# A change to a kernel

A Trainium2 kernel in Tile. Each change is traced through the code before it is run; then its result is given, and at the end why.

## The inputs

From the reference program:

~~~python
D_MODEL = 2048
BATCH = 1
SEQ = 128
DEPTH = 2
DEC_BATCH = 1
DEC_SEQ = 128
PAST_LEN = 128
GRID_W = 64
HEAD_DIM = 128
NA_HEADS = 4
GQA_Q_HEADS = 8
GQA_KV_HEADS = 2
GQA_GROUP = GQA_Q_HEADS // GQA_KV_HEADS
DIFF_HEADS = 4
DIFF_QK_DIM = HEAD_DIM // 2
NA_KH = 8
NA_KW = 16
NA_QC = NA_KW
NA_CB = 2 * NA_KW
Q_BLOCK = 128
D_FF = 4 * D_MODEL
ROPE_THETA = 10000.0
EPS = 1e-6
N_MOD = 6
NEG_BIG = -1e30
NA_W = NA_HEADS * HEAD_DIM
GQA_QW = GQA_Q_HEADS * HEAD_DIM
GQA_KVW = GQA_KV_HEADS * HEAD_DIM
DIFF_W = DIFF_HEADS * HEAD_DIM
D_IN = 3 * NA_W + GQA_QW + 2 * GQA_KVW + 3 * DIFF_W
D_MIX = NA_W + GQA_QW + DIFF_W
IN_SPLITS = (NA_W, 2 * NA_W, 3 * NA_W,
             3 * NA_W + GQA_QW,
             3 * NA_W + GQA_QW + GQA_KVW,
             3 * NA_W + GQA_QW + 2 * GQA_KVW,
             3 * NA_W + GQA_QW + 2 * GQA_KVW + DIFF_W,
             3 * NA_W + GQA_QW + 2 * GQA_KVW + 2 * DIFF_W)
kernel_name = "hybrid_diffusion_prefix_trunk_step"
~~~

The reference program's inputs, by name, type and shape:

~~~text
x_prompt: float32 [1, 128, 2048]
x_sample: float32 [1, 128, 2048]
c: float32 [1, 2048]
cache_na_k: float32 [1, 2, 128, 4, 128]
cache_na_v: float32 [1, 2, 128, 4, 128]
cache_gqa_k: float32 [1, 2, 128, 2, 128]
cache_gqa_v: float32 [1, 2, 128, 2, 128]
cache_diff_k: float32 [1, 2, 128, 4, 128]
cache_diff_v: float32 [1, 2, 128, 4, 128]
c_ctx: float32 [2048]
w_ada: float32 [2, 2048, 12288]
b_ada: float32 [2, 12288]
norm_g: float32 [2, 4, 2048]
w_in: float32 [2, 2048, 4608]
w_out: float32 [2, 2048, 2048]
na_rpb: float32 [2, 4, 15, 31]
gqa_q_g: float32 [2, 128]
gqa_k_g: float32 [2, 128]
diff_lam: float32 [2, 4, 64]
diff_g: float32 [2, 128]
w_up: float32 [2, 2048, 8192]
w_down: float32 [2, 8192, 2048]
~~~

## The kernel

This version passes the check below. Parts that the changes do not touch are left out, as marked.

~~~python
import math
from contextlib import ExitStack
import numpy as np
import concourse.bass as bass
import concourse.tile as tile
from concourse import mybir
from concourse._compat import with_exitstack
F32 = mybir.dt.float32
F32R = mybir.dt.float32r
FP8 = mybir.dt.float8e5
AF = mybir.ActivationFunctionType
ALU = mybir.AluOpType
AX = mybir.AxisListType
PSUM = bass.MemoryType.PSUM
DRAM = bass.MemoryType.DRAM
L = 2
D = 2048
P = 128
KT = D // P
EPS = 1e-6
NEG = -1e30
NRAW = 5
NW = 3
NTMP = 3
NB = 4
NACC = 4
TAIL = 4
OPERANDS = ("big", "XT0", "XT1", "XT2", "XT3", "stg", "tmp")
G_A, G_M = [(2, b) for b in range(4)], [(5, b) for b in range(4)]
M_A = [(i, f) for f in range(4) for i in range(2)]
M_M = [(3 + i, f) for f in range(4) for i in range(2)]
DV_BLOCKS = [G_M, M_A + M_M[:4] + G_A[:3] + G_M]
PE_BLOCKS = [M_A[2:] + G_A + M_M, M_M[4:] + G_A[3:]]
C_ID, C_GC, C_GS, C_DC, C_DS, C_MK, C_END = 0, 128, 256, 384, 448, 512, 576
# ... lines 35 to 38 left out
    for half, co, so in ((32, C_GC, C_GS), (16, C_DC, C_DS)):
# ... lines 40 to 53 left out
@with_exitstack
def trunk(ctx: ExitStack, tc: tile.TileContext, I, O):
    nc = tc.nc
    pe, act, dve, pool = nc.tensor, nc.scalar, nc.vector, nc.gpsimd
    lead = ctx.enter_context(tc.tile_pool(name="lead", bufs=1))
    wp = ctx.enter_context(tc.tile_pool(name="wp", bufs=1))
    op = ctx.enter_context(tc.tile_pool(name="op", bufs=1))
    const = ctx.enter_context(tc.tile_pool(name="const", bufs=1))
    sp = ctx.enter_context(tc.tile_pool(name="sp", bufs=1))
    ps = ctx.enter_context(tc.tile_pool(name="ps", bufs=1, space=PSUM))
    dp = ctx.enter_context(tc.tile_pool(name="dp", bufs=1, space=DRAM))
    def sb(shape, tag, bufs=1, dt=F32):
        pl = op if tag in OPERANDS else sp
        return pl.tile(shape, dt, tag=tag, bufs=bufs, name=tag)
    def psm():
        return ps.tile([P, 512], F32, tag="m", bufs=7 - NACC, name="m")
    cs = const.tile([P, C_END], F32, name="cs")
# ... lines 71 to 73 left out
    sT = const.tile([P, KT, 34], F32, name="sT")
    baT = const.tile([P, L, 96], F32, name="baT")
    ngT = lead.tile([P, L, 4, KT], F32, name="ngT")
    hf = const.tile([P, 8], F32, name="hf")
    mods = [[(lead if 4 * l + i < 3 else const).tile([P, KT, 2], F32, name=f"mod{l}_{i}") for i in range(4)]
            for l in range(L)]
    biasB = const.tile([P, 4, P], F32, name="biasB")
    bcs = const.tile([P, 3, P], F32, name="bcs")
    lam = const.tile([P, 1], F32, name="lam")
    ssA = [const.tile([P, 2, 4], F32, name=f"ssA{i}") for i in range(2)]
    st1 = const.tile([P, 16], F32, name="st1")
    def rstd(out, ss, n, width):
        dve.tensor_scalar(out, ss, 1.0 / n, EPS, ALU.mult, ALU.add)
        pool.tensor_tensor(out, out, hf[:, 0:width], ALU.pow)
    def behind(inst, first):
        if first is not None:
            tc.add_manual_dep(inst.ins, first.ins.name,
                              mybir.DependencyInfo(mybir.DependencyClass.NoSync, mybir.DependencyReason.DATA),
                              reason="issue order")
    mark = {"pt": None, "res": None, "xt": None}
    def tr(out, in_):
        pe.transpose(out, in_, ident)
    def startup():
        for s in range(2):
            x[s] = sb([P, D], "big", 5)
            nc.sync.dma_start(x[s], xd[s])
        cT = sb([P, 2, KT], "cT")
        nc.scalar.dma_start(cT, I["cT"])
        nc.scalar.dma_start(cs, I["consts"])
        nc.scalar.dma_start(baT, I["baT"])
        nc.scalar.dma_start(ngT, I["ngT"])
        dve.memset(sT, 0.0)
        dve.memset(hf, -0.5)
        for v in range(2):
            act.activation(sT[:, :, 2 + v], cT[:, v, :], AF.Silu)
    ada_live = {}
    def ada_mm(l, blks, t, kq, raw, half=None):
        w = 512 if half is None else 256
        if (t, kq) == (0, 0):
            ada_live["ps"] = ps.tile([P, 512], F32, tag="ada", bufs=1, name="ada")
        pa = ada_live["ps"]
        end = t == len(blks) - 1 and kq == 3
        for g in range(4):
            pe.matmul(pa[32 * g:32 * g + 32, 0:w], sT[:, 4 * kq + g, 2 - 2 * t:34 - 2 * t], raw[:, g * w:(g + 1) * w],
                      start=((t, kq) == (0, 0)), stop=end, tile_position=(0, 32 * g))
        if end:
            pt = sb([P, 512], "pt")
            mark["pt"] = act.activation(pt[:, 0:w], pa[:, 0:w], AF.Copy)
            fast.append(ada_post(l, blks, pt, 0 if half is None else 2 * half, w // P))
    gates = [const.tile([P, 2, KT], F32, name=f"gate{w}") for w in range(2)]
    made = set()
    gate_d = {}
    def ada_post(l, blks, pt, j0, nj):
        yield
        m = psm()
        for j in range(nj):
            tr(m[:, j * P:(j + 1) * P], pt[:, j * P:(j + 1) * P])
        yield
        nv = 2 * len(blks)
        red = st1[:, 0:nv * nj].rearrange("p (j v) -> p j v", v=nv)
        dve.tensor_reduce(red, m[:, 0:nj * P].rearrange("p (j g c) -> p j c g", g=4, c=32)[:, :, 0:nv, :], AX.X,
                          ALU.add)
        for t, (sec, blk) in enumerate(blks):
            r = red[:, :, 2 * t:2 * t + 2]
            if sec in (2, 5):
                gate_fin(l, sec, blk, r)
            else:
                mod_fin(l, sec, blk, r, j0, nj)
    def mod_fin(l, sec, blk, red, j0=0, nj=4):
        w = 0 if sec < 3 else 1
        is_sc = sec in (1, 4)
        dst = mods[l][2 * w + (0 if is_sc else 1)]
        k0, k1 = 4 * blk + j0, 4 * blk + j0 + nj
# ... lines 147 to 154 left out
    sB = [const.tile([P, D], F32, name=f"sB{v}") for v in range(2)]
    sB_d = dp.tile([2, D], F32, name="silu")
    dv_live = {}
    def load_sb():
        for v in range(2):
            nc.sync.dma_start(sB[v], I["crow"][v:v + 1, :].to_broadcast([P, D]))
        for v in range(2):
            act.activation(sB[v], sB[v], AF.Silu)
            nc.sync.dma_start(sB_d[v:v + 1, :], sB[v][0:1, :])
    def reload_sb():
        for v in range(2):
            nc.sync.dma_start(sB[v], sB_d[v:v + 1, :].to_broadcast([P, D]))
# ... lines 167 to 185 left out
        k0 = 4 * blk
# ... lines 187 to 193 left out
    def gate_rows(l, w):
# ... lines 195 to 200 left out
        gate_d[l, w] = dp.tile([2, D], F32, tag="gd", bufs=2, name="gd")
        nc.sync.dma_start(gate_d[l, w].rearrange("v (k p) -> (v k) p", p=P), t)
    def load_gates(l, w, rows, c):
        for v in range(2):
            nc.sync.dma_start(rows[v][:, c], gate_d[l, w][v:v + 1, c].to_broadcast([P, c.stop - c.start]))
    XT = [None] * 4
    xr = [None, None]
    nt = [None]
    def new_xt():
        for f in range(4):
            XT[f] = sb([P, 4, 2, 256], f"XT{f}", dt=F32R)
    def make_xt(l, w, f, j0=0, j1=4):
        scl, sh = mods[l][2 * w], mods[l][2 * w + 1]
        c, cn = slice(512 * f + P * j0, 512 * f + P * j1), slice(P * j0, P * j1)
        for s in range(2):
            r = xr[s][:, s:s + 1]
            xn, t = nt[0][:, 2 * s], nt[0][:, 2 * s + 1]
            if s == 0:
                dve.tensor_scalar(xn[:, cn], x[s][:, c], r, None, ALU.mult)
            else:
                act.activation(xn[:, cn], x[s][:, c], AF.Copy, scale=r)
            m = psm()
            for j in range(j0, j1):
                tr(m[:, j * P:(j + 1) * P], xn[:, j * P:(j + 1) * P])
            step = 2 if f == 0 else 4
            for j in range(j0, j1):
                k = 4 * f + j
                jc = slice(j * P, (j + 1) * P)
                if s == 0:
                    dve.tensor_scalar(t[:, jc], m[:, jc], scl[:, k, s:s + 1], sh[:, k, s:s + 1], ALU.mult, ALU.add)
                else:
                    act.activation(t[:, jc], m[:, jc], AF.Identity, bias=sh[:, k, s:s + 1], scale=scl[:, k, s:s + 1])
                if (j + 1) % step == 0:
                    i = j + 1 - step
                    tv = t[:, i * P:(j + 1) * P].rearrange("p (j q) -> p j q", j=step)
                    hi = XT[f][:, i:j + 1, 0, s * P:(s + 1) * P]
                    act.activation(hi, tv, AF.Copy)
                    lo = dve.tensor_tensor(XT[f][:, i:j + 1, 1, s * P:(s + 1) * P], tv, hi.bitcast(F32), ALU.subtract)
        mark["xt"] = lo
    def pre_norm_first():
        nt[0] = sb([P, 4, 512], "big", 5)
        for s in range(2):
            r = st2()
            ss2 = st2()
            for n in range(4):
                j = sb([P, 512], "tmp", NTMP)
                act.activation(j, x[s][:, 512 * n:512 * n + 512], AF.Square, accum_out=ss2[:, n:n + 1])
            dve.tensor_reduce(r[:, s:s + 1], ss2[:, 0:4], AX.X, ALU.add)
            rstd(r[:, s:s + 1], r[:, s:s + 1], D, 1)
            xr[s] = r
    def st2():
        return sb([P, 8], "st2", 8)
    def store_x():
        for s in range(2):
            xd[s] = dp.tile([P, D], F32, tag="xd", bufs=4, name="xd")
            nc.sync.dma_start(xd[s], x[s])
    def load_x():
        for s in range(2):
            x[s] = sb([P, D], "stg", 4)
            nc.sync.dma_start(x[s], xd[s])
    def residual(rows, ss, last, s):
        if not last and s == 0:
            nt[0] = sb([P, 4, 512], "big", 5)
        r = st2()
        dve.tensor_reduce(r[:, 0:1], ss[:, s, :], AX.X, ALU.add)
        rstd(r[:, 0:1], r[:, 0:1], D, 1)
        ss2 = st2()
        for n in range(4):
            c = slice(n * 512, (n + 1) * 512)
            u = dve.scalar_tensor_tensor(x[s][:, c], rows[s][:, c], r[:, 0:1], x[s][:, c], ALU.mult, ALU.add)
            if last:
                nc.sync.dma_start(O["yp" if s == 0 else "ys"][:, c], x[s][:, c])
            else:
                q = act.activation(rows[s][:, c], x[s][:, c], AF.Square, accum_out=ss2[:, n:n + 1])
                if s == 1 and n == 2:
                    behind(q, mark["pt"])
        if s == 0:
            mark["res"] = u
        if not last:
            xr[s] = st2()
            dve.tensor_reduce(xr[s][:, s:s + 1], ss2[:, 0:4], AX.X, ALU.add)
            rstd(xr[s][:, s:s + 1], xr[s][:, s:s + 1], D, 1)
    class Group:
        def __init__(self, ntile, nk, lhs, done, seg=None):
            self.n, self.nk, self.lhs, self.done = ntile, nk, lhs, done
            self.segs = [0, nk] if seg is None else seg
            self.acc = None
            self.q = self.cnt = 0
        def run(self, steps):
            if self.acc is None:
                self.acc = [[ps.tile([P, 512], F32, tag="acc", bufs=NACC, name="acc") for _ in range(self.n)]
                            for _ in range(2)]
            q, i0 = self.q, self.cnt - self.segs[self.q]
            seg = self.segs[q + 1] - self.segs[q]
            end = i0 + len(steps) == seg
            for s in range(2):
                for n in range(self.n):
                    a = self.acc[s][n]
                    for i, (kt, wh, wl) in enumerate(steps):
                        first, last = i0 + i == 0, i0 + i == seg - 1
                        c = slice(n * 512, (n + 1) * 512)
                        xh, xl = self.lhs(kt, s, 0), self.lhs(kt, s, 1)
                        pe.matmul(a, xh, wh[:, c], start=first, stop=False)
                        pe.matmul(a, xh, wl[:, c], start=False, stop=False)
                        pe.matmul(a, xl, wh[:, c], start=False, stop=last)
                    if end:
                        self.done(s, n, a, q)
            self.cnt += len(steps)
            if end:
                self.acc = None
                self.q += 1
        def left(self):
            return self.segs[self.q + 1] - self.cnt
    def lhs_of(tiles, base=0):
        def f(kt, s, p):
            k = kt - base
            return tiles[k // 4][:, k % 4, p, s * P:(s + 1) * P]
        return f
# ... lines 319 to 334 left out
    def head_norm(v, heads, g):
# ... lines 336 to 344 left out
        for s in range(2):
            for h in range(heads):
                c = slice(h * P, (h + 1) * P)
                i = s * heads + h
                dve.scalar_tensor_tensor(v[:, s, c], v[:, s, c], r[:, i:i + 1], g, ALU.mult, ALU.mult)
    def transposed(dst, src, n, scale=None):
        m = psm()
        for j in range(n):
# ... lines 353 to 355 left out
        act.activation(dst, mv, AF.Copy, scale=1.0 if scale is None else scale)
    def load_cache(nm, l, w):
        t = sb([P, 512], "ck" if nm.endswith("k") else "cv")
        nc.sync.dma_start(t[:, 0:w], I[nm][l])
        return t
    def split_out(sub, s, m):
        mv = m.rearrange("p (j q) -> p j q", j=4)
        hi = sub[:, :, 0, s * P:(s + 1) * P]
        act.activation(hi, mv, AF.Copy)
        dve.tensor_tensor(sub[:, :, 1, s * P:(s + 1) * P], mv, hi.bitcast(F32), ALU.subtract)
    def softmax_unit(s, qT, kT, vs, sub, bias):
        nch = 1 + s
        keys = P * nch
        wk = sb([P, 2, 4, 256], "big", 5)
# ... lines 370 to 500 left out
            wk = sb([P, 2, 4, 256], "big", 5)
# ... lines 502 to 569 left out
    def layer_consts(l):
        li = 0.8 - 0.6 * math.exp(-0.3 * l)
        for i, nm in enumerate(("qg", "kg", "dg")):
            nc.sync.dma_start(bcs[:, i, :], I[nm][l:l + 1, :].to_broadcast([P, P]))
        dve.tensor_scalar(bcs[:, 2, :], bcs[:, 2, :], 1.0 - li, None, ALU.mult)
        lf = sb([P, 512], "cv")
        nc.sync.dma_start(lf[:, 0:256], I["lam"][l:l + 1, :].to_broadcast([P, 256]))
        lv = lf[:, 0:256].rearrange("p (a b d) -> p a b d", a=2, b=2)
        pv = lf[:, 256:384].rearrange("p (a d) -> p a d", a=2)
        dve.tensor_tensor(pv, lv[:, :, 0, :], lv[:, :, 1, :], ALU.mult)
        r = st2()
        dve.tensor_reduce(r[:, 0:2], pv, AX.X, ALU.add)
        act.activation(r[:, 0:2], r[:, 0:2], AF.Exp)
        dve.tensor_tensor(lam, r[:, 0:1], r[:, 1:2], ALU.subtract)
        dve.tensor_scalar(lam, lam, li, None, ALU.add)
        rz = lf[0:12, 384:511]
        dve.memset(rz, 0.0)
        nc.sync.dma_start(rz[:, 48:79], I["rpb"][l])
        sc = dp.tile([12, 64, 127], F32, tag="rpbz", bufs=1, name="rpbz")
        nc.sync.dma_start(sc, rz.unsqueeze(1).to_broadcast([12, 64, 127]))
        for rq in range(2):
            for rk in range(2):
                row = rk - rq + 1
                b0 = sc[row:row + 1, 0, 63:127]
                src = bass.AP(tensor=b0.tensor, offset=b0.offset, ap=[[126, 64], [3 * 64 * 127, 4], [1, 64]])
                nc.sync.dma_start(biasB[rq * 64:(rq + 1) * 64, :, rk * 64:(rk + 1) * 64], src)
        bv = biasB.rearrange("p h (r c) -> p (h r) c", r=2)
        dve.tensor_tensor(bv, bv, cs[:, C_MK:C_MK + 64].unsqueeze(1).to_broadcast([P, 8, 64]), ALU.add)
    items = []
    fast, slow, dvq, pend = [], [], [], []
    def flush_up():
        while pend:
            f, *a = pend.pop(0)
            f(*a)
    def step_list(lst, n):
        for _ in range(n):
            if not lst:
                return
            try:
                next(lst[0])
            except StopIteration:
                lst.pop(0)
    def drain(g):
        while g in slow or g in fast:
            step_list(fast, 1)
            step_list(slow, 1)
    def call(fn):
        items.append(("call", fn))
    def ada_items(l, blocks):
        o = len(blocks) % 2
        sets = [blocks[:o]] * o + [blocks[i:i + 2] for i in range(o, len(blocks), 2)]
        return [("ada", I["w_ada"][_pe_no(l, b), kq], (l, bs, t, kq))
                for bs in sets for t, b in enumerate(bs) for kq in range(4)]
    def dv_items(l, blocks):
        return [("dv", I["w_adaT"][_dv_no(l, b), j], (l, *b, j)) for b in blocks for j in range(4)]
    def ahead(ada):
        held = []
        def load():
            for i, it in enumerate(ada):
                t = sb([P, 2048], f"XT{i}")
                nc.sync.dma_start(t, it[1])
                held.append(t)
        def use():
            for t, it in zip(held, ada):
                ada_mm(*it[2], t)
                step_list(fast, 1)
        return load, use
    def weave(trunk_items, fill, dv=(), tail=0):
        nt = sum(1 for i in trunk_items if i[0] == "t")
        nf = (len(fill) - tail) // 2 * 2
        t = used = done = 0
        for it in trunk_items:
            items.append(it)
            if it[0] == "t":
                t += 1
                while used < nf and (used + 1) * nt < t * nf:
                    items.extend(fill[used:used + 2])
                    used += 2
                while done < len(dv) and done * nt < t * len(dv):
                    items.append(dv[done])
                    done += 1
        items.extend(fill[used:])
        items.extend(dv[done:])
    def tchunks(src, base, n, grp, kts_of, pre=None):
        out = []
        for c in range(n):
            kts = kts_of(c)
            h = len(kts) // 2
            out.append(("t", src[base + c], grp, (kts[:h], kts[h:]), pre if pre is None else pre(kts)))
        return out
    for l in range(L):
        S = {}
        def stg_done(key, ntile, after=None, S=S, nseg=5 if l == 0 else 1):
            def f(s, n, a, q):
                if key not in S:
                    S[key] = sb([P, 2, ntile, 512], "stg", 4)
                o = S[key][:, s, n, :]
                if q == 0:
                    act.activation(o, a, AF.Copy)
                else:
                    dve.tensor_tensor(o, o, a, ALU.add)
                if s == 1 and n == ntile - 1 and q == nseg - 1 and after is not None:
                    after()
            return f
        def begin(S=S):
            S["oT"] = [sb([P, 4, 2, 256], "big", 5, F32R) for _ in range(4)]
        def start_gqa(S=S, l=l):
            S["g_gqa"] = gqa(l, S["34"], S["56"], S["oT"])
            slow.append(S["g_gqa"])
        def start_diff(S=S, l=l):
            S["g_diff"] = diff(l, S["56"], S["78"], S["oT"])
            slow.append(S["g_diff"])
        def start_na(S=S, l=l):
            S["g_na"] = na(l, S["01"], S["2"], S["oT"])
            slow.append(S["g_na"])
        xl = lhs_of(XT)
        k2 = lambda c: [2 * c, 2 * c + 1]
        k4 = lambda c: [4 * c + i for i in range(4)]
        wi = I["w_in"][l]
        call(new_xt)
        call(begin)
        after = {"34": None, "56": start_gqa, "78": start_diff, "01": None}
        gr = [Group(2, KT, xl, stg_done(key, 2, after[key]), [0, 2, 4, 8, 12, 16] if l == 0 else None) for key in after]
        cG = [tchunks(wi, 8 * i, 8, g, k2) for i, g in enumerate(gr)]
        g2 = Group(1, KT, xl, stg_done("2", 1, start_na, nseg=1))
        c2 = tchunks(wi, 32, 4, g2, k4)
        if l == 0:
            items.insert(0, ("call", startup))
# ... lines 698 to 711 left out
            for f in range(1, 4):
# ... lines 713 to 720 left out
                else:
                    weave(ch, fill[:8])
            weave(c2, fill[8:16])
            rest, fill = [], fill[16:]
        else:
            for f in range(4):
                call(lambda f=f: make_xt(1, 0, f))
            cG[0].insert(3, ("call", store_x))
            cG[0].insert(1, ("call", reload_sb))
            rest = [c for cg in cG for c in cg] + c2
            fill = ada_items(1, M_M[5:])
            dv = dv_items(1, G_A[:3])
        def o_lhs(S=S):
            return lambda kt, s, p: S["oT"][kt // 4][:, kt % 4, p, s * P:(s + 1) * P]
        def need(kts, S=S):
            g = "g_na" if kts[0] < 4 else ("g_gqa" if kts[0] < 12 else "g_diff")
            return lambda: drain(S[g])
        def wout_gates(nh, S=S, l=l):
            def f():
                drain_fast()
                if "rows" not in S:
                    S["rows"] = [sb([P, D], "stg", 4) for _ in range(2)]
                load_gates(l, 0, S["rows"], slice(1024 * nh, 1024 * nh + 1024))
            return f
        def wout_done(nh, S=S, l=l):
            def f(s, n, a, _):
                nt = 2 * nh + n
                c = slice(nt * 512, (nt + 1) * 512)
                j = sb([P, 512], "tmp", NTMP)
                act.activation(j, a, AF.Square, accum_out=ssA[0][:, s, nt:nt + 1])
                dve.tensor_tensor(S["rows"][s][:, c], S["rows"][s][:, c], a, ALU.mult)
                if (nt, s) == (1, 1):
                    load_x()
                if (nt, s) == (3, 0):
                    residual(S["rows"], ssA[0], False, 0)
            return f
        ko = lambda c: [(2 * c + 4) % KT, (2 * c + 5) % KT]
        pre, fill = fill[-4:], fill[:-4]
        load, use = ahead(pre)
        for nh in range(2):
            rest += tchunks(I["w_out"][l], 8 * nh, 8, Group(2, KT, o_lhs(), wout_done(nh)), ko, need)
            rest.insert(-3, ("call", wout_gates(nh)))
            if nh == 0:
                rest.append(("call", load))
        cut = 0 if l == 0 else 40
        nf = (len(fill) - TAIL) * cut // len(rest) // 2 * 2
        if cut:
            weave(rest[:cut], fill[:nf], dv)
        weave(rest[cut:], fill[nf:], tail=TAIL)
        def after_attn(S=S, l=l, use=use):
            mark["tail"] = mark["pt"]
            use()
            drain_dv()
            drain_fast()
            new_xt()
            mark["pt"] = mark["tail"]
            residual(S["rows"], ssA[0], False, 1)
        call(after_attn)
        for f in range(4):
            call(lambda f=f, l=l: make_xt(l, 1, f))
        M = {"a": [None] * 16}
        def up_evict(A, t, s):
            m = psm()
            for j in range(4):
                tr(m[:, j * P:(j + 1) * P], t[:, j * P:(j + 1) * P])
            u = sb([P, 512], "tmp", NTMP)
            act.activation(u, m, AF.Square)
            hi = A[:, :, 0, s * P:(s + 1) * P]
            uv = u.rearrange("p (j q) -> p j q", j=4)
            act.activation(hi, uv, AF.Copy)
            dve.tensor_tensor(A[:, :, 1, s * P:(s + 1) * P], uv, hi.bitcast(F32), ALU.subtract)
        def up_done(g, M=M):
            def f(s, n, a, _):
                if s == 0:
                    M["a"][2 * g + n] = sb([P, 4, 2, 256], "big", 5, F32R)
                t = sb([P, 512], "qT", 2)
                act.activation(t, a, AF.Relu)
                flush_up()
                pend.append((up_evict, M["a"][2 * g + n], t, s))
            return f
        def down_done(q, nh, M=M, l=l):
            def f(s, n, a, _):
                if "rows" not in M:
                    M["rows"] = [sb([P, D], "stg", 4) for _ in range(2)]
                nt = 2 * nh + n
                c = slice(nt * 512, (nt + 1) * 512)
                rw = M["rows"][s]
                if q == 0:
                    act.activation(rw[:, c], a, AF.Copy)
                else:
                    dve.tensor_tensor(rw[:, c], rw[:, c], a, ALU.add)
                if q == 3:
                    drain_fast()
                    j = sb([P, 512], "tmp", NTMP)
                    act.activation(j, rw[:, c], AF.Square, accum_out=ssA[1][:, s, nt:nt + 1])
                    dve.tensor_tensor(rw[:, c], rw[:, c], sB[s][:, c], ALU.mult)
                    if (nt, s) == (3, 0):
                        residual(M["rows"], ssA[1], l == L - 1, 0)
            return f
        if l + 1 < L:
            last = ada_items(1, G_A[3:] + M_M[4:5])
            load, use = ahead(last[4:])
        rest = []
        for q in range(4):
            for g in range(2 * q, 2 * q + 2):
                rest += tchunks(I["w_up"][l], 8 * g, 8, Group(2, KT, xl, up_done(g)), k2)
            for nh in range(2):
                al = lambda kt, s, p, M=M, q=q: M["a"][4 * q + kt // 4][:, kt % 4, p, s * P:(s + 1) * P]
                rest += tchunks(I["w_down"][l], 16 * q + 8 * nh, 8, Group(2, KT, al, down_done(q, nh)), k2)
            if q == 3 and l + 1 < L:
                rest.insert(-8, ("call", load))
        if l + 1 < L:
            rest.insert(1, ("call", load_sb))
            g, m = dv_items(0, G_M), dv_items(1, M_A + M_M[:4])
            dv = [x for i in range(16) for x in m[3 * i:3 * i + 3] + g[i:i + 1]]
            weave(rest[:4], [])
            weave(rest[4:115], [], dv)
            call(lambda: (drain_dv(), drain_fast()))
            items.append(rest[115])
            call(lambda l=l: load_gates(l, 1, sB, slice(0, D)))
            call(lambda l=l: layer_consts(l + 1))
            items.extend(rest[116:])
            items.extend(last[:4])
        else:
            weave(rest[:2], [])
            weave(rest[2:100], [], dv_items(1, G_M))
            call(lambda: (drain_dv(), drain_fast()))
            items.append(rest[100])
            call(lambda l=l: load_gates(l, 1, sB, slice(0, D)))
            items.extend(rest[101:])
        def after_mlp(M=M, l=l, use=use):
            if l + 1 < L:
                mark["tail"] = mark["pt"]
                use()
                mark["pt"] = mark["tail"]
            drain_fast()
            residual(M["rows"], ssA[1], l == L - 1, 1)
        call(after_mlp)
    def drain_dv():
        while dvq:
            step_list(dvq, 1)
    def drain_fast():
        while fast:
            step_list(fast, 1)
    chunks = [it for it in items if it[0] != "call"]
    raws = {}
    state = {"dma": 0, "live": 0, "split": 0, "credit": 0.0}
    subs = [(i, j) for i, it in enumerate(chunks) if it[0] == "t" for j in range(2)]
    sub_no = {}
    for k, v in enumerate(subs):
        sub_no[v] = k
    splits = {}
    def issue():
        while state["dma"] < len(chunks) and state["live"] < NRAW:
            i = state["dma"]
            r = wp.tile([P, 2048], F32, tag="raw", bufs=NRAW, name="raw")
            nc.sync.dma_start(r[:, 0:chunks[i][1].shape[1]], chunks[i][1])
            raws[i] = r
            state["dma"] += 1
            state["live"] += 1
    def split_to(k):
        while state["split"] <= min(k, len(subs) - 1):
            i, j = subs[state["split"]]
            if i not in raws:
                return
            r = raws[i][:, j * 1024:(j + 1) * 1024]
            wh = wp.tile([P, 1024], F32R, tag="wh", bufs=NW, name="wh")
            wl = wp.tile([P, 1024], F32R, tag="wl", bufs=NW, name="wl")
            act.activation(wh, r, AF.Copy)
            behind(dve.tensor_tensor(wl, r, wh.bitcast(F32), ALU.subtract), mark["res"])
            splits[(i, j)] = (wh, wl)
            state["split"] += 1
            if j == 1:
                del raws[i]
                state["live"] -= 1
                issue()
    ci = 0
    for it in items:
        if it[0] == "call":
            it[1]()
            continue
        issue()
# ... lines 903 to 909 left out
            def release():
                state["live"] -= 1
                issue()
# ... lines 913 to 915 left out
        else:
            if it[4] is not None:
                it[4]()
            g, ksub = it[2], it[3]
            w = 512 * g.n
            whole = g.left() == 2 * len(ksub[0])
            steps = []
            for j in range(2):
                split_to(sub_no[(ci, j)] + NW - 1)
                wh, wl = splits.pop((ci, j))
                steps += [(kt, wh[:, i * w:(i + 1) * w], wl[:, i * w:(i + 1) * w]) for i, kt in enumerate(ksub[j])]
                if not whole:
                    g.run(steps)
                    steps = []
                elif j == 1:
                    g.run(steps)
                flush_up()
                step_list(fast, 1)
                step_list(slow, 2)
                state["credit"] += 0.5 + 0.5 * (len(dvq) > 1)
                if state["credit"] >= 1.0:
                    step_list(dvq, 1)
                    state["credit"] -= 1.0
        ci += 1
    drain_fast()
def _pe_no(l, b):
    return PE_BLOCKS[l].index(b) + l * len(PE_BLOCKS[0])
def _dv_no(l, b):
    return DV_BLOCKS[l].index(b) + l * len(DV_BLOCKS[0])
def _f(a):
    return np.ascontiguousarray(a)
def _layout(v):
# ... lines 948 to 958 left out
    for a, b in (("c_na_k", "cache_na_k"), ("c_na_v", "cache_na_v"), ("c_gqa_k", "cache_gqa_k"),
                 ("c_gqa_v", "cache_gqa_v"), ("c_diff_k", "cache_diff_k"), ("c_diff_v", "cache_diff_v")):
        g[a] = _f(v[b].reshape(L, P, -1))
    def tiles(w, kt):
        l, k, n = w.shape
        return w.reshape(l, k // (P * kt), kt, P, n).transpose(0, 1, 3, 2, 4).reshape(l, k // (P * kt), P, kt * n)
# ... lines 965 to 975 left out
    g["w_out"] = _f(np.concatenate([tiles(wo[:, :, o:o + 1024], 2) for o in (0, 1024)], 1))
    g["w_up"] = _f(np.concatenate([tiles(v["w_up"][:, :, o:o + 1024], 2) for o in range(0, 8192, 1024)], 1))
    g["w_down"] = _f(np.concatenate(
        [tiles(v["w_down"][:, k:k + 2048, o:o + 1024], 2) for k in range(0, 8192, 2048) for o in (0, 1024)], 1))
    return g
_OUTS = {"yp": (P, D), "ys": (P, D), "nk": (L, P, 512), "nv": (L, P, 512), "gk": (L, P, 256), "gv": (L, P, 256),
         "dk": (L, P, 512), "dv": (L, P, 512)}
def build(tc, I, O):
    trunk(tc, I, O)
def kernel(**inputs):
# ... lines 986 to 989 left out
    I = {k[:-3]: nc.dram_tensor(k, a.shape, mybir.dt.from_np(a.dtype), kind="ExternalInput").ap()
         for k, a in arrays.items()}
    O = {k: nc.dram_tensor(k + "_out", s, F32, kind="ExternalOutput").ap() for k, s in _OUTS.items()}
# ... lines 993 to 999 left out
~~~

## The check

Each version is built for the chip and then run in the instruction-level simulator with its race detector on. The run must end, and the outputs must be finite and agree with the reference within bounds. A version can fail by a data race, a semaphore race, a deadlock, NaN or inf, wrong values, a read of memory that it has not written, or a refusal by the build. The simulator fills memory that was never written with NaN and refuses most reads of bytes that still belong to an earlier tile. Tile gives a tile its slot at its first write; tiles of one tag take their slots in the order in which the code first writes them, while other ready work may be reordered; a deadlock over slots is found when the kernel is built.

## Change 1, to the kernel above

~~~diff
--- before.py
+++ after.py
@@ -54,7 +54,21 @@
 @with_exitstack
 def trunk(ctx: ExitStack, tc: tile.TileContext, I, O):
     nc = tc.nc
-    pe, act, dve, pool = nc.tensor, nc.scalar, nc.vector, nc.gpsimd
+    mark = {"xt": None, "keep": False}
+    class Engine:
+        def __init__(self, e):
+            self.e = e
+        def __getattr__(self, name):
+            f = getattr(self.e, name)
+            def g(*a, **k):
+                i = f(*a, **k)
+                if mark["keep"]:
+                    tc.keep_in_program_order(i)
+                return i
+            return g
+    pe, act, dve, pool = Engine(nc.tensor), Engine(nc.scalar), Engine(nc.vector), Engine(nc.gpsimd)
+    def keep(on):
+        mark["keep"] = on
     lead = ctx.enter_context(tc.tile_pool(name="lead", bufs=1))
     wp = ctx.enter_context(tc.tile_pool(name="wp", bufs=1))
     op = ctx.enter_context(tc.tile_pool(name="op", bufs=1))
@@ -90,7 +104,6 @@
             tc.add_manual_dep(inst.ins, first.ins.name,
                               mybir.DependencyInfo(mybir.DependencyClass.NoSync, mybir.DependencyReason.DATA),
                               reason="issue order")
-    mark = {"pt": None, "res": None, "xt": None}
     def tr(out, in_):
         pe.transpose(out, in_, ident)
     def startup():
@@ -109,17 +122,25 @@
     ada_live = {}
     def ada_mm(l, blks, t, kq, raw, half=None):
         w = 512 if half is None else 256
-        if (t, kq) == (0, 0):
+        no = ada_live.get("no", 0)
+        if no == 0:
             ada_live["ps"] = ps.tile([P, 512], F32, tag="ada", bufs=1, name="ada")
         pa = ada_live["ps"]
-        end = t == len(blks) - 1 and kq == 3
+        end = no == 4 * len(blks) - 1
+        ada_live["no"] = 0 if end else no + 1
         for g in range(4):
             pe.matmul(pa[32 * g:32 * g + 32, 0:w], sT[:, 4 * kq + g, 2 - 2 * t:34 - 2 * t], raw[:, g * w:(g + 1) * w],
-                      start=((t, kq) == (0, 0)), stop=end, tile_position=(0, 32 * g))
+                      start=(no == 0), stop=end, tile_position=(0, 32 * g))
         if end:
+            ada_live["end"] = (l, blks, 0 if half is None else 2 * half, w)
+            if not mark["keep"]:
+                ada_end()
+    def ada_end():
+        if "end" in ada_live:
+            l, blks, j0, w = ada_live.pop("end")
             pt = sb([P, 512], "pt")
-            mark["pt"] = act.activation(pt[:, 0:w], pa[:, 0:w], AF.Copy)
-            fast.append(ada_post(l, blks, pt, 0 if half is None else 2 * half, w // P))
+            act.activation(pt[:, 0:w], ada_live["ps"][:, 0:w], AF.Copy)
+            fast.append(ada_post(l, blks, pt, j0, w // P))
     gates = [const.tile([P, 2, KT], F32, name=f"gate{w}") for w in range(2)]
     made = set()
     gate_d = {}
@@ -206,37 +227,42 @@
     XT = [None] * 4
     xr = [None, None]
     nt = [None]
-    def new_xt():
-        for f in range(4):
+    def new_xt(fs=range(4)):
+        for f in fs:
             XT[f] = sb([P, 4, 2, 256], f"XT{f}", dt=F32R)
+    def xt_turn(f, s, j0, j1):
+        c, cn = slice(512 * f + P * j0, 512 * f + P * j1), slice(P * j0, P * j1)
+        r = xr[s][:, s:s + 1]
+        xn = nt[0][:, 2 * s]
+        if s == 0:
+            dve.tensor_scalar(xn[:, cn], x[s][:, c], r, None, ALU.mult)
+        else:
+            act.activation(xn[:, cn], x[s][:, c], AF.Copy, scale=r)
+        m = psm()
+        for j in range(j0, j1):
+            tr(m[:, j * P:(j + 1) * P], xn[:, j * P:(j + 1) * P])
+        return m
+    def xt_fin(l, w, f, s, m, j0, j1):
+        scl, sh = mods[l][2 * w], mods[l][2 * w + 1]
+        t = nt[0][:, 2 * s + 1]
+        step = 2 if f == 0 else 4
+        for j in range(j0, j1):
+            k = 4 * f + j
+            jc = slice(j * P, (j + 1) * P)
+            if s == 0:
+                dve.tensor_scalar(t[:, jc], m[:, jc], scl[:, k, s:s + 1], sh[:, k, s:s + 1], ALU.mult, ALU.add)
+            else:
+                act.activation(t[:, jc], m[:, jc], AF.Identity, bias=sh[:, k, s:s + 1], scale=scl[:, k, s:s + 1])
+            if (j + 1) % step == 0:
+                i = j + 1 - step
+                tv = t[:, i * P:(j + 1) * P].rearrange("p (j q) -> p j q", j=step)
+                hi = XT[f][:, i:j + 1, 0, s * P:(s + 1) * P]
+                act.activation(hi, tv, AF.Copy)
+                mark["xt"] = dve.tensor_tensor(XT[f][:, i:j + 1, 1, s * P:(s + 1) * P], tv, hi.bitcast(F32),
+                                               ALU.subtract)
     def make_xt(l, w, f, j0=0, j1=4):
-        scl, sh = mods[l][2 * w], mods[l][2 * w + 1]
-        c, cn = slice(512 * f + P * j0, 512 * f + P * j1), slice(P * j0, P * j1)
         for s in range(2):
-            r = xr[s][:, s:s + 1]
-            xn, t = nt[0][:, 2 * s], nt[0][:, 2 * s + 1]
-            if s == 0:
-                dve.tensor_scalar(xn[:, cn], x[s][:, c], r, None, ALU.mult)
-            else:
-                act.activation(xn[:, cn], x[s][:, c], AF.Copy, scale=r)
-            m = psm()
-            for j in range(j0, j1):
-                tr(m[:, j * P:(j + 1) * P], xn[:, j * P:(j + 1) * P])
-            step = 2 if f == 0 else 4
-            for j in range(j0, j1):
-                k = 4 * f + j
-                jc = slice(j * P, (j + 1) * P)
-                if s == 0:
-                    dve.tensor_scalar(t[:, jc], m[:, jc], scl[:, k, s:s + 1], sh[:, k, s:s + 1], ALU.mult, ALU.add)
-                else:
-                    act.activation(t[:, jc], m[:, jc], AF.Identity, bias=sh[:, k, s:s + 1], scale=scl[:, k, s:s + 1])
-                if (j + 1) % step == 0:
-                    i = j + 1 - step
-                    tv = t[:, i * P:(j + 1) * P].rearrange("p (j q) -> p j q", j=step)
-                    hi = XT[f][:, i:j + 1, 0, s * P:(s + 1) * P]
-                    act.activation(hi, tv, AF.Copy)
-                    lo = dve.tensor_tensor(XT[f][:, i:j + 1, 1, s * P:(s + 1) * P], tv, hi.bitcast(F32), ALU.subtract)
-        mark["xt"] = lo
+            xt_fin(l, w, f, s, xt_turn(f, s, j0, j1), j0, j1)
     def pre_norm_first():
         nt[0] = sb([P, 4, 512], "big", 5)
         for s in range(2):
@@ -258,54 +284,108 @@
         for s in range(2):
             x[s] = sb([P, D], "stg", 4)
             nc.sync.dma_start(x[s], xd[s])
-    def residual(rows, ss, last, s):
-        if not last and s == 0:
-            nt[0] = sb([P, 4, 512], "big", 5)
+    def res_scale(ss, s):
         r = st2()
         dve.tensor_reduce(r[:, 0:1], ss[:, s, :], AX.X, ALU.add)
         rstd(r[:, 0:1], r[:, 0:1], D, 1)
+        return r
+    def res_add(rows, r, s, last):
         ss2 = st2()
         for n in range(4):
             c = slice(n * 512, (n + 1) * 512)
-            u = dve.scalar_tensor_tensor(x[s][:, c], rows[s][:, c], r[:, 0:1], x[s][:, c], ALU.mult, ALU.add)
+            dve.scalar_tensor_tensor(x[s][:, c], rows[s][:, c], r[:, 0:1], x[s][:, c], ALU.mult, ALU.add)
             if last:
                 nc.sync.dma_start(O["yp" if s == 0 else "ys"][:, c], x[s][:, c])
             else:
-                q = act.activation(rows[s][:, c], x[s][:, c], AF.Square, accum_out=ss2[:, n:n + 1])
-                if s == 1 and n == 2:
-                    behind(q, mark["pt"])
-        if s == 0:
-            mark["res"] = u
-        if not last:
-            xr[s] = st2()
-            dve.tensor_reduce(xr[s][:, s:s + 1], ss2[:, 0:4], AX.X, ALU.add)
-            rstd(xr[s][:, s:s + 1], xr[s][:, s:s + 1], D, 1)
+                act.activation(rows[s][:, c], x[s][:, c], AF.Square, accum_out=ss2[:, n:n + 1])
+        return ss2
+    def res_norm(s, ss2):
+        xr[s] = st2()
+        dve.tensor_reduce(xr[s][:, s:s + 1], ss2[:, 0:4], AX.X, ALU.add)
+        rstd(xr[s][:, s:s + 1], xr[s][:, s:s + 1], D, 1)
+    edge = {}
+    def edge_done(rows, ss, s, n, last, mul):
+        if (n, s) == (3, 0):
+            mul()
+            edge["r0"] = res_scale(ss, 0)
+        elif (n, s) == (2, 1):
+            edge["ss2"] = res_add(rows, edge["r0"], 0, last)
+            mul()
+        elif (n, s) == (3, 1):
+            if not last:
+                nt[0] = sb([P, 4, 512], "big", 5)
+                res_norm(0, edge["ss2"])
+            mul()
+            edge["r1"] = res_scale(ss, 1)
+            edge["rows"] = rows
+        else:
+            mul()
+    def edge_turn():
+        new_xt([0])
+        edge["m"] = xt_turn(0, 0, 0, 2)
+    def edge_head(l, w):
+        def f(s, j, part):
+            if (s, j) == (0, 0):
+                part(0, True, True)
+                part(1, True, False)
+                xt_fin(l, w, 0, 0, edge["m"], 0, 2)
+                ss2 = res_add(edge["rows"], edge["r1"], 1, False)
+                part(1, False, True)
+                res_norm(1, ss2)
+            elif (s, j) == (1, 0):
+                xt_fin(l, w, 0, 1, xt_turn(0, 1, 0, 2), 0, 2)
+                edge["m"] = xt_turn(0, 0, 2, 4)
+            elif (s, j) == (1, 1):
+                xt_fin(l, w, 0, 0, edge["m"], 2, 4)
+                xt_fin(l, w, 0, 1, xt_turn(0, 1, 2, 4), 2, 4)
+                part(2, True, True)
+        return f
+    def edge_items(l, w, tail, held, first):
+        use = lambda a, b: call(lambda: held(a, b))
+        use(0, 1)
+        items.extend(tail[:3])
+        call(edge_turn)
+        items.extend(tail[3:])
+        use(1, 4)
+        call(lambda: new_xt([1, 2, 3]))
+        first[2].head = edge_head(l, w)
+        items.append(first)
+        call(ada_end)
+        call(lambda: make_xt(l, w, 1))
+        call(lambda: keep(False))
     class Group:
         def __init__(self, ntile, nk, lhs, done, seg=None):
             self.n, self.nk, self.lhs, self.done = ntile, nk, lhs, done
             self.segs = [0, nk] if seg is None else seg
-            self.acc = None
+            self.acc = self.head = None
             self.q = self.cnt = 0
-        def run(self, steps):
+            self.final = False
+        def run(self, steps, hook=None):
             if self.acc is None:
                 self.acc = [[ps.tile([P, 512], F32, tag="acc", bufs=NACC, name="acc") for _ in range(self.n)]
                             for _ in range(2)]
             q, i0 = self.q, self.cnt - self.segs[self.q]
             seg = self.segs[q + 1] - self.segs[q]
-            end = i0 + len(steps) == seg
+            num = sum(len(st) for st in steps)
+            end = i0 + num == seg
             for s in range(2):
-                for n in range(self.n):
-                    a = self.acc[s][n]
-                    for i, (kt, wh, wl) in enumerate(steps):
-                        first, last = i0 + i == 0, i0 + i == seg - 1
-                        c = slice(n * 512, (n + 1) * 512)
-                        xh, xl = self.lhs(kt, s, 0), self.lhs(kt, s, 1)
-                        pe.matmul(a, xh, wh[:, c], start=first, stop=False)
-                        pe.matmul(a, xh, wl[:, c], start=False, stop=False)
-                        pe.matmul(a, xl, wh[:, c], start=False, stop=last)
-                    if end:
-                        self.done(s, n, a, q)
-            self.cnt += len(steps)
+                i1 = i0
+                for j, st in enumerate(steps):
+                    if hook is not None:
+                        st = hook(s, j)
+                    for n in range(self.n):
+                        a = self.acc[s][n]
+                        for i, (kt, wh, wl) in enumerate(st):
+                            first, last = i1 + i == 0, i1 + i == seg - 1
+                            c = slice(n * 512, (n + 1) * 512)
+                            xh, xl = self.lhs(kt, s, 0), self.lhs(kt, s, 1)
+                            pe.matmul(a, xh, wh[:, c], start=first, stop=False)
+                            pe.matmul(a, xh, wl[:, c], start=False, stop=False)
+                            pe.matmul(a, xl, wh[:, c], start=False, stop=last)
+                        if end and j == len(steps) - 1:
+                            self.done(s, n, a, q)
+                    i1 += len(st)
+            self.cnt += num
             if end:
                 self.acc = None
                 self.q += 1
@@ -629,10 +709,9 @@
                 t = sb([P, 2048], f"XT{i}")
                 nc.sync.dma_start(t, it[1])
                 held.append(t)
-        def use():
-            for t, it in zip(held, ada):
+        def use(a, b):
+            for t, it in list(zip(held, ada))[a:b]:
                 ada_mm(*it[2], t)
-                step_list(fast, 1)
         return load, use
     def weave(trunk_items, fill, dv=(), tail=0):
         nt = sum(1 for i in trunk_items if i[0] == "t")
@@ -686,8 +765,9 @@
         k2 = lambda c: [2 * c, 2 * c + 1]
         k4 = lambda c: [4 * c + i for i in range(4)]
         wi = I["w_in"][l]
-        call(new_xt)
-        call(begin)
+        if l == 0:
+            call(new_xt)
+            call(begin)
         after = {"34": None, "56": start_gqa, "78": start_diff, "01": None}
         gr = [Group(2, KT, xl, stg_done(key, 2, after[key]), [0, 2, 4, 8, 12, 16] if l == 0 else None) for key in after]
         cG = [tchunks(wi, 8 * i, 8, g, k2) for i, g in enumerate(gr)]
@@ -723,10 +803,11 @@
             weave(c2, fill[8:16])
             rest, fill = [], fill[16:]
         else:
-            for f in range(4):
-                call(lambda f=f: make_xt(1, 0, f))
-            cG[0].insert(3, ("call", store_x))
-            cG[0].insert(1, ("call", reload_sb))
+            edge_items(l, 0, *end_mlp, cG[0].pop(0))
+            call(begin)
+            cG[0].insert(2, ("call", store_x))
+            cG[0].insert(1, ("call", lambda: make_xt(1, 0, 3)))
+            cG[0].insert(0, ("call", lambda: (make_xt(1, 0, 2), reload_sb())))
             rest = [c for cg in cG for c in cg] + c2
             fill = ada_items(1, M_M[5:])
             dv = dv_items(1, G_A[:3])
@@ -748,17 +829,18 @@
                 c = slice(nt * 512, (nt + 1) * 512)
                 j = sb([P, 512], "tmp", NTMP)
                 act.activation(j, a, AF.Square, accum_out=ssA[0][:, s, nt:nt + 1])
-                dve.tensor_tensor(S["rows"][s][:, c], S["rows"][s][:, c], a, ALU.mult)
+                mul = lambda: dve.tensor_tensor(S["rows"][s][:, c], S["rows"][s][:, c], a, ALU.mult)
+                edge_done(S["rows"], ssA[0], s, nt, False, mul)
                 if (nt, s) == (1, 1):
                     load_x()
-                if (nt, s) == (3, 0):
-                    residual(S["rows"], ssA[0], False, 0)
             return f
         ko = lambda c: [(2 * c + 4) % KT, (2 * c + 5) % KT]
         pre, fill = fill[-4:], fill[:-4]
         load, use = ahead(pre)
         for nh in range(2):
-            rest += tchunks(I["w_out"][l], 8 * nh, 8, Group(2, KT, o_lhs(), wout_done(nh)), ko, need)
+            go = Group(2, KT, o_lhs(), wout_done(nh))
+            go.final = nh == 1
+            rest += tchunks(I["w_out"][l], 8 * nh, 8, go, ko, need)
             rest.insert(-3, ("call", wout_gates(nh)))
             if nh == 0:
                 rest.append(("call", load))
@@ -766,18 +848,10 @@
         nf = (len(fill) - TAIL) * cut // len(rest) // 2 * 2
         if cut:
             weave(rest[:cut], fill[:nf], dv)
-        weave(rest[cut:], fill[nf:], tail=TAIL)
-        def after_attn(S=S, l=l, use=use):
-            mark["tail"] = mark["pt"]
-            use()
-            drain_dv()
-            drain_fast()
-            new_xt()
-            mark["pt"] = mark["tail"]
-            residual(S["rows"], ssA[0], False, 1)
-        call(after_attn)
-        for f in range(4):
-            call(lambda f=f, l=l: make_xt(l, 1, f))
+        weave(rest[cut:-1], fill[nf:-TAIL])
+        call(lambda: (drain_dv(), drain_fast()))
+        items.append(rest[-1])
+        end_attn = fill[-TAIL:], use
         M = {"a": [None] * 16}
         def up_evict(A, t, s):
             m = psm()
@@ -813,9 +887,8 @@
                     drain_fast()
                     j = sb([P, 512], "tmp", NTMP)
                     act.activation(j, rw[:, c], AF.Square, accum_out=ssA[1][:, s, nt:nt + 1])
-                    dve.tensor_tensor(rw[:, c], rw[:, c], sB[s][:, c], ALU.mult)
-                    if (nt, s) == (3, 0):
-                        residual(M["rows"], ssA[1], l == L - 1, 0)
+                    mul = lambda: dve.tensor_tensor(rw[:, c], rw[:, c], sB[s][:, c], ALU.mult)
+                    edge_done(M["rows"], ssA[1], s, nt, l == L - 1, mul)
             return f
         if l + 1 < L:
             last = ada_items(1, G_A[3:] + M_M[4:5])
@@ -826,36 +899,35 @@
                 rest += tchunks(I["w_up"][l], 8 * g, 8, Group(2, KT, xl, up_done(g)), k2)
             for nh in range(2):
                 al = lambda kt, s, p, M=M, q=q: M["a"][4 * q + kt // 4][:, kt % 4, p, s * P:(s + 1) * P]
-                rest += tchunks(I["w_down"][l], 16 * q + 8 * nh, 8, Group(2, KT, al, down_done(q, nh)), k2)
+                gd = Group(2, KT, al, down_done(q, nh))
+                gd.final = (q, nh) == (3, 1)
+                rest += tchunks(I["w_down"][l], 16 * q + 8 * nh, 8, gd, k2)
             if q == 3 and l + 1 < L:
                 rest.insert(-8, ("call", load))
+        first = rest.pop(0)
+        edge_items(l, 1, *end_attn, first)
+        rest.insert(0, ("call", lambda l=l: make_xt(l, 1, 2)))
+        rest.insert(2, ("call", lambda l=l: (drain_fast(), make_xt(l, 1, 3))))
         if l + 1 < L:
             rest.insert(1, ("call", load_sb))
             g, m = dv_items(0, G_M), dv_items(1, M_A + M_M[:4])
             dv = [x for i in range(16) for x in m[3 * i:3 * i + 3] + g[i:i + 1]]
-            weave(rest[:4], [])
-            weave(rest[4:115], [], dv)
+            weave(rest[:6], [])
+            weave(rest[6:117], [], dv)
             call(lambda: (drain_dv(), drain_fast()))
-            items.append(rest[115])
+            items.append(rest[117])
             call(lambda l=l: load_gates(l, 1, sB, slice(0, D)))
             call(lambda l=l: layer_consts(l + 1))
-            items.extend(rest[116:])
-            items.extend(last[:4])
+            items.extend(rest[118:])
+            end_mlp = last[:4], use
         else:
-            weave(rest[:2], [])
-            weave(rest[2:100], [], dv_items(1, G_M))
+            weave(rest[:4], [])
+            weave(rest[4:102], [], dv_items(1, G_M))
             call(lambda: (drain_dv(), drain_fast()))
-            items.append(rest[100])
+            items.append(rest[102])
             call(lambda l=l: load_gates(l, 1, sB, slice(0, D)))
-            items.extend(rest[101:])
-        def after_mlp(M=M, l=l, use=use):
-            if l + 1 < L:
-                mark["tail"] = mark["pt"]
-                use()
-                mark["pt"] = mark["tail"]
-            drain_fast()
-            residual(M["rows"], ssA[1], l == L - 1, 1)
-        call(after_mlp)
+            items.extend(rest[103:])
+            call(lambda M=M: (res_add(M["rows"], edge["r1"], 1, True), keep(False)))
     def drain_dv():
         while dvq:
             step_list(dvq, 1)
@@ -878,22 +950,29 @@
             raws[i] = r
             state["dma"] += 1
             state["live"] += 1
-    def split_to(k):
-        while state["split"] <= min(k, len(subs) - 1):
-            i, j = subs[state["split"]]
-            if i not in raws:
-                return
-            r = raws[i][:, j * 1024:(j + 1) * 1024]
+    def split_part(k, hi, lo):
+        i, j = subs[k]
+        if i not in raws:
+            return False
+        r = raws[i][:, j * 1024:(j + 1) * 1024]
+        if hi:
             wh = wp.tile([P, 1024], F32R, tag="wh", bufs=NW, name="wh")
             wl = wp.tile([P, 1024], F32R, tag="wl", bufs=NW, name="wl")
             act.activation(wh, r, AF.Copy)
-            behind(dve.tensor_tensor(wl, r, wh.bitcast(F32), ALU.subtract), mark["res"])
             splits[(i, j)] = (wh, wl)
+        if lo:
+            wh, wl = splits[(i, j)]
+            dve.tensor_tensor(wl, r, wh.bitcast(F32), ALU.subtract)
             state["split"] += 1
             if j == 1:
                 del raws[i]
                 state["live"] -= 1
                 issue()
+        return True
+    def split_to(k):
+        while state["split"] <= min(k, len(subs) - 1):
+            if not split_part(state["split"], True, True):
+                return
     ci = 0
     for it in items:
         if it[0] == "call":
@@ -920,15 +999,35 @@
             w = 512 * g.n
             whole = g.left() == 2 * len(ksub[0])
             steps = []
+            pairs = lambda j, t: [(kt, t[0][:, i * w:(i + 1) * w], t[1][:, i * w:(i + 1) * w])
+                                  for i, kt in enumerate(ksub[j])]
+            k0 = sub_no[(ci, 0)]
+            if whole and g.final:
+                split_to(k0 + 1)
+                keep(True)
+            if g.head is not None:
+                got = {}
+                def hook(s, j, g=g, hk=g.head):
+                    hk(s, j, lambda k, hi, lo: split_part(k0 + k, hi, lo))
+                    if j not in got:
+                        got[j] = pairs(j, splits.pop((ci, j)))
+                    return got[j]
+                g.head = None
+                g.run(ksub, hook)
+                ci += 1
+                continue
             for j in range(2):
-                split_to(sub_no[(ci, j)] + NW - 1)
+                if not (whole and g.final):
+                    split_to(k0 + j + NW - 1)
                 wh, wl = splits.pop((ci, j))
-                steps += [(kt, wh[:, i * w:(i + 1) * w], wl[:, i * w:(i + 1) * w]) for i, kt in enumerate(ksub[j])]
+                steps += pairs(j, (wh, wl))
                 if not whole:
-                    g.run(steps)
+                    g.run([steps])
                     steps = []
                 elif j == 1:
-                    g.run(steps)
+                    g.run([steps])
+                    if g.final:
+                        break
                 flush_up()
                 step_list(fast, 1)
                 step_list(slow, 2)
~~~

### Trace

1. Hunks, in order.
- Engine handles are wrapped by `Engine`; while `mark["keep"]` is set, each instruction goes to `tc.keep_in_program_order`. `mark` loses "pt" and "res".
- `ada_mm` counts calls in `ada_live["no"]`; the eviction to `pt` moves to `ada_end` (tag "ada", one PSUM bank; "pt", one slot).
- `make_xt` is cut into `xt_turn` and `xt_fin` (tag "m", 3 banks; XT0 to XT3).
- `residual` becomes `res_scale`, `res_add`, `res_norm`, driven by `edge_done`, `edge_turn`, `edge_head`, `edge_items` (st2, big, stg).
- `Group.run` takes a list of step lists and a hook.
- `use(a, b)`, the weaves and the `rest` indices change.
- `split_to` is cut into `split_part` (wh, wl, 3 slots; raw, 5 slots); the main loop gains `final` and `head` paths.

2. Does the wrapper alter a call? `g` forwards arguments and returns `i`, so `inst.ins` still works in `behind`. Printed uses of `mark["pt"]` and `mark["res"]` are all removed. `ada_mm` reads `mark["keep"]`, set at the top. The body of `keep_in_program_order` is not printed; what it does beyond its name is not judged.

3. Is the new ada order still one accumulation? At the end of attention the last eight items are one pair of blocks: `sets` puts a lone block first. The tail is t=0, kq 0..3; `pre` is t=1, kq 0..3. The new order is pre[0] (t=1, kq=0), tail[0..2], tail[3], pre[1..3]. The old test `(t, kq) == (0, 0)` would start late; the new one is `no == 0`. Calls give no = 0,1,...,7, and `end = no == 4 * len(blks) - 1` is 7. All earlier sets are whole, so `no` is 0 before `use(0, 1)`. In layer 1, `M_M[5:]` has 3 blocks: 4 items, then 8; the weave takes the first 4, leaving the pair.

4. Does a start clear a neighbour? The Trainium skill's PSUM page says a `first_mm` clears the 2 KiB bank over the quadrants written. The four g matmuls write partitions 32g to 32g+31, one quadrant each, so the four starts do not touch one another. Each write covers 32 rows, with sT shifted by 2t and zero elsewhere, so t=1 first leaves its sum right.

5. Can the bank be reused before `ada_end` reads it? With keep on, call 7 stores "end" and evicts nothing. `call(ada_end)` follows `first`, with no ada item between, and reads `ada_live["ps"]`, still the same tile. Closed.

6. XT0 as raw weight against XT0 as operand. `load` puts held[0] in XT0. `use(0, 1)` reads it, then `edge_turn` calls `new_xt([0])`, first written by `xt_fin` in the hook. held[1..3] are read by `use(1, 4)` before `new_xt([1, 2, 3])`. Every old reader is emitted before the new first write. For the MLP, `rest.insert(-8, ("call", load))` comes after the last up group, chunks c104 to c111, which reads XT last. Closed.

7. The final chunk. `left()` is 16-14=2 and `2 * len(ksub[0])` is 2, so `whole` holds. Say its subs are k, k+1. The chunk before it split up to k+1 at its j=1, or `split_to(k0 + 1)` does it now. No look-ahead follows, so `state["split"]` is k+2 at `first`. After the final chunk's raw is freed the live raws are four tail items and `first`: 5 = NRAW. So `split_part` finds `first` in `raws`, and no `splits.pop` misses.

8. Residual order. Done calls come as (nt,s) = (2,0),(3,0),(2,1),(3,1). At (3,0): mul, then r0, with four ssA columns written for s=0. At (2,1): `res_add` for row 0. At (3,1): nt[0] and xr[0], then mul, r1 and rows. `edge_turn` reads x[0] and xr[0], both written, and writes its part of nt[0] before the transposes read it. `mul` is called at once, so its closure is not stale. x was reloaded at (1,1). On the last layer row 0 is stored at (2,1) and row 1 by the closing `res_add`.

9. The hooked chunk, by hand, with subs k0, k0+1, k0+2.
- (0,0): split k0; wh of k0+1; `xt_fin` for s=0, kt 0 and 1; `res_add` for row 1; wl of k0+1; xr[1].
- Matmul s=0, kt 0 reads XT0 columns 0:128 of j=0, written.
- (0,1): pops k0+1, whose wl exists; matmul s=0, kt 1.
- (1,0): turn and fin for s=1, j 0..2; turn for s=0, j 2..4. Matmul s=1, kt 0.
- (1,1): both halves finished, then k0+2 split.
- Start falls at i1+i == 0 for each s, and `cnt` grows by 2. `got` keeps the popped weights for s=1. Every operand precedes its matmul.

10. Could wh or wl deadlock? Three slots: k0 takes the one left by the final chunk; k0+1 and k0+2 replace that chunk's two, whose matmuls are emitted. The next chunk asks at its j=0 for k0+3 and k0+4, replacing k0 and k0+1, whose last matmuls precede. Is the raw for k0+2 loaded? The next chunk is c1 in all three edges, and the four ada items freed slots. Closed.

11. PSUM m and acc under fixed engine order. Live m tiles: one from `edge_turn`, or one plus the new turn; at most 2 of 3. Banks are 3+1+4=8. The four new acc tiles follow the final chunk's done calls, which hold the last reads. `fast` and `slow` were drained: `drain_fast` precedes the final chunk, and ko ends with na kts whose `need` ran. So each slot waits only on work emitted earlier.

12. st2, big and stg. st2 takes r0, ss2, xr0, r1, ss2, xr1: 6 of 8. nt is the fifth big beside four operand tiles; `begin` only names oT, written later. stg holds two rows and two x; M["rows"] is first written long after the hook's last read of S["rows"].

13. Are mods ready? The tail pair ends at f=3 in attention. `drain_fast` runs before `make_xt(l, 1, 3)`, placed after c1, which uses kt 2 and 3 of XT0. Chunk c2 needs XT1, made; c4 needs XT2. At the MLP edge the tail makes G_A[3] and (3,2) for a later norm, so layer 1's w=0 mods come from the dv items drained earlier.

14. Shifted indices. Layer 0: rest is [make 2, load_sb, c1, make 3, c2, ...], so rest[117] is c115, where c114 was. Gates load after c115; the first use is at c119. Layer 1: rest[102] is c101, and use is again at c119. The suspicion that +2 should be +1 closes: one chunk later is harmless.

15. Weighing. No fault was found. The riskiest new access is the early `xt_fin` into XT0 while its neighbours still hold ada weights; `use(0, 1)` ahead of `edge_turn` closes it. What remains open is the unprinted behaviour of the order call and the left-out loop lines. The forecast is a pass.

Verdict before the run: it passes the check (chance of passing: 80 in 100).

### Result

The version passed the check. It also gave the right result on a Trainium2 chip.

## Why change 1 passed

A near version read memory that it had not written, or went out of bounds:

~~~text
RuntimeError: Attempt to read data for sbuf tensor mod0_2_82 (id: 13) accessed memory that's uninitialized
~~~

From that version to this one:

~~~diff
--- before.py
+++ after.py
@@ -908,5 +908,5 @@
         edge_items(l, 1, *end_attn, first)
         rest.insert(0, ("call", lambda l=l: make_xt(l, 1, 2)))
-        rest.insert(2, ("call", lambda l=l: make_xt(l, 1, 3)))
+        rest.insert(2, ("call", lambda l=l: (drain_fast(), make_xt(l, 1, 3))))
         if l + 1 < L:
             rest.insert(1, ("call", load_sb))
~~~

The easiest break is in the modulation vectors of the block finished last before the MLP. In layer 0 the tail pair is (3, 3) and (4, 3); `mod_fin` sends sec 4 to `mods[0][2]`, columns from `k0 = 4 * blk + j0`, that is 12 to 15. `make_xt(0, 1, 3)` reads `scl[:, k, s:s + 1]` at those columns.

Their writer is now later. `ada_end` only appends `ada_post` to `fast`, after the `first` chunk, whose path ends in `continue` without stepping `fast`. `ada_post` yields twice, so its reduction and `mod_fin` run on the third `next`. Only c1 lies between `ada_end` and `make_xt(l, 1, 3)`, and it calls `step_list(fast, 1)` twice. Two steps leave the transposes emitted and the vectors unwritten.

`(drain_fast(), make_xt(l, 1, 3))` supplies the third step. The near version lacked just that call, and its message names `mod0_2`, the tile of that scale, as uninitialized. The access is likely the first `xt_fin` read for f=3; the message prints no instruction.

The rule comes from the code and the message: the writer must be emitted before the reader, since Tile orders a read only behind writes it has already been given. Layer 1 has the same pattern.

The trace in hindsight. The forecast was right. Step 13 decided it: it places `drain_fast` before `make_xt(l, 1, 3)` after c1, the very line the near run lacked. It did not count the three `next` calls against the two that c1 gives, and step 15 ranked XT0 as riskier. Recounted: no = 0 to 7, 6 of 8 st2, 5 raws, c115 and c101 all hold. Step 2 left the order call's body open, and step 15 the left-out loop lines; the pass settles both for the simulator, and the chip run gave the right result.

To carry over. When a change delays the start of a generator that writes a tile, count its `next` calls up to the final write against the steps taken before the first reader is emitted, and check that a drain covers any shortfall.
